# A change to a kernel

A Trainium2 kernel in raw Bass. Each change is traced through the code before it is run; then its result is given, and at the end why.

## The inputs

From the reference program:

~~~python
D_MODEL = 1024
BATCH = 1
SEQ = 256
DEPTH = 2
HEAD_DIM = 64
N_HEADS = D_MODEL // HEAD_DIM
SB_HEADS = N_HEADS // 4
DIL_HEADS = N_HEADS - SB_HEADS
DIL_PATTERNS = ((128, 1), (512, 4), (2048, 16))
DIL_GROUP_HEADS = DIL_HEADS // len(DIL_PATTERNS)
OUT_WIDTH = (SB_HEADS + DIL_GROUP_HEADS) * HEAD_DIM
BLOCK = 128
N_BUCKETS = 32
MAX_DISTANCE = 2048
D_FF = 2816
RWKV_HEAD = 64
RWKV_HEADS = D_MODEL // RWKV_HEAD
D_DECAY_LORA = 64
D_AAA_LORA = 64
D_GATE_LORA = 160
NORM_EPS = 1e-6
GN_EPS = 64e-5
NEG_INF = -1e30
N_EVEN = (DEPTH + 1) // 2
N_ODD = DEPTH // 2
GRID_W = 64
CTX_LEN = 256
Q_BLOCK = 128
ROPE_THETA = 10000.0
EPS = 1e-6
N_MOD = 6
N_BRANCH = 3
CONV_DIM = 512
CONV_WIDTH = 31
MLA_HEADS = 8
MLA_Q_RANK = 384
MLA_KV_RANK = 256
MLA_NOPE = 64
MLA_ROPE = 32
MLA_V = 64
MLA_QK = MLA_NOPE + MLA_ROPE
GQA_HEADS = 8
GQA_KV_HEADS = 2
GQA_HEAD_DIM = 64
GQA_GROUP = GQA_HEADS // GQA_KV_HEADS
FFN_CONV_WIDTH = 3
MLA_SCALE = MLA_QK ** -0.5
def setup_inputs(seed=0):
    out = dict(first_inputs(seed))
    for name, value in second_inputs(seed + 1).items():
        if name != "x":
            out[name + "_2"] = value
    return out
def setup_inputs(seed=0):
    import zlib
    import numpy as np
    out = dict(_drawn_inputs(seed))
    spreads = {}
    factors = {'attn_q_norm': 7.578,
     'attn_k_norm': 7.41,
     'rw_w1': 8.0,
     'rw_w2': 8.0,
     'rw_a1': 3.104,
     'rw_a2': 3.08,
     'rw_kk': 5.546,
     'rw_lnx_g': 2.925,
     'rw_lnx_b': 8.0,
     'ctx_2': 4.494,
     'b_mod_2': 5.698,
     'g_norm1_2': 8.0,
     'g_norm2_2': 3.517,
     'b_gate_2': 8.0,
     'conv_dw_b_2': 8.0,
     'conv_ln_g_2': 8.0,
     'conv_ln_b_2': 8.0,
     'g_q_a_2': 8.0,
     'w_q_b_2': 3.815,
     'g_kv_a_2': 8.0,
     'g_mla_q_2': 8.0,
     'g_mla_k_2': 8.0,
     'g_gqa_q_2': 8.0,
     'g_gqa_k_2': 8.0,
     'ffn_dw_b_2': 8.0}
    for name, (base, spread) in spreads.items():
        noise = np.random.default_rng([zlib.crc32(name.encode()), seed]).standard_normal(out[name].shape)
        drawn = base * np.exp(spread * noise) if base else spread * noise
        out[name] = __import__('jax').numpy.asarray(drawn.astype(out[name].dtype))
    for name, factor in factors.items():
        out[name] = (out[name] * factor).astype(out[name].dtype)
    return out
~~~

## The kernel

This version passes the check below. Parts that the changes do not touch are left out, as marked.

~~~python
from contextlib import ExitStack
import concourse.bass as bass
import concourse.mybir as mybir
import numpy as np
F32 = mybir.dt.float32
F32R = mybir.dt.float32r
BF16 = mybir.dt.bfloat16
ALU = mybir.AluOpType
ACT = mybir.ActivationFunctionType
AX_X = mybir.AxisListType.X
P = 128
D = 1024
KT = D // P
S = 256
# ... lines 15 to 36 left out
QUARTERS = 4
RING = 3
BLOCKS = 16
# ... lines 40 to 142 left out
class Weights:
# ... lines 144 to 146 left out
    def take(self, blocks=1):
        t, b = divmod(self.n, BLOCKS)
        if b == 0:
            self.pe.wait_ge(self.loaded[t % RING], 16 * (t // RING + 1))
            self.pending = t > 0
        self.n += blocks
        return self.ring[:, t % RING, b * P:(b + blocks) * P]
    def used(self, mm):
        if self.pending:
            mm.then_inc(self.freed, 1)
            self.pending = False
    def skip(self):
        self.n += -self.n % BLOCKS
def build(nc, d, out, ffn_tiles, stream_tiles):
    tiles = d["weights"].shape[0]
    ctx = ExitStack()
    with ctx:
# ... lines 164 to 187 left out
        def parts(name, at, *shape):
            return nc.alloc_sbuf_tensor_at(name, [P, *shape], F32R, offset=arena_at + 4 * at)
# ... lines 190 to 199 left out
        ps = ctx.enter_context(nc.psum_tensor("ps", [P, 8, 512], F32))
# ... lines 201 to 228 left out
        merged_parts = [parts("merged_high", 14336, 4, S), parts("merged_low", 10240, 4, S)]
# ... lines 230 to 262 left out
        LORA_TILE = ffn_tiles[2] + FTILES
# ... lines 264 to 267 left out
        T_first = [carve(16384 + 1024 * c, RW_HEADS, HD, parts=HD) for c in range(NT)]
# ... lines 269 to 283 left out
        root_parts = nc.alloc_sbuf_tensor_at("root_parts", [P, S], F32R, offset=rstd_at + 4 * 768)[0:ROOTS, :]
        qk_root = [std[0:ROOTS, i, 0:S] for i in range(2)]
        qk_inverse = [rstd[0:ROOTS, i, 0:S] for i in range(2)]
# ... lines 287 to 292 stand in the diff
        mod_part = carve(8192, 2 * MOD_GROUP, 2)
        gp = [carve(4096 + 1032 * i, 4, S + 2) for i in range(2)]
        tc = [carve(6160 + 1024 * i, 4, S) for i in range(2)]
# ... lines 296 to 325 left out
        STREAMS = [dict(i=0, x=cx, cond=1, layer=0, slot=0, rope=False, full=True, ready="c_ready", need=0),
                   dict(i=1, x=x[:], cond=0, layer=0, slot=S, rope=True, full=True, ready="x_ready", need=6),
                   dict(i=2, x=cx, cond=1, layer=1, slot=0, rope=False, full=False, ready="c_ready", need=2),
                   dict(i=3, x=x[:], cond=0, layer=1, slot=S, rope=True, full=True, ready="x_ready", need=8)]
        NORMS = {0: 6, 1: 8, 2: 10, 3: 11}
        FULL = {0: 0, 1: 1, 3: 2}
        HEADS = MH + GH
# ... lines 333 to 339 stand in the diff
            halves_first += len(t["halves"])
            t["ends"] = dict(enumerate((2, 4, 6, 8, 10, 11, 12, 14, 16, 18, 20) if t["full"] else (2, 3, 4, 5)))
            if t["full"]:
                t["ends"].update({19 + p: 22 + 2 * p for p in range(12)})
            t["mm"] = mm_first
            mm_first += MM_STREAM if t["full"] else MM_KEYS
        loaded = [sem(f"tile_loaded{i}") for i in range(RING)]
        mod_in = [sem(f"mod_loaded{i}") for i in range(2)]
# ... lines 348 to 354 stand in the diff
            gn_sum gn_mean gn_sq bonus_gated y_ready
            c_ready cond_in cond_ready mod_used mod_done w_high w_low h_high h_low half_high half_low half_used stream_h_high stream_h_low up_used conv_done silu_ready in_sq in_ss in_std in_normed glu_gated glu_in glu_sum glu_sq glu_ss glu_std glu_norm part_high part_low branch_sum
            mq_sq mq_ss q_summed mk_sq mk_ss mk_std mk_normed rot_m_done rot_used roped at_s at_max at_e at_p at_t at_pt at_o""".split()
# ... lines 358 to 361 left out
        def _(sp):
# ... lines 363 to 381 left out
            def behind_ffn(n):
                refill(ffn_tiles[n], min(FTILES, tiles - RING - ffn_tiles[n]), s["w_low"], 2 * n * FTILES + 2, 2)
            def behind_others(first, last):
                refill(first, last - first, s["freed"], first + 1, 1)
            def behind_halves(t):
                split = t["halves"]
# ... lines 388 to 398 left out
                upto = again
                while both(upto):
                    upto += 1
                refill(t["tile"] + again, upto - again, s["half_low"], t["half"] + split.index(2 * again) + 2, 2)
                return t["tile"] + upto
            for n in range(len(ffn_tiles)):
# ... lines 405 to 411 stand in the diff
            whole = out.rearrange("p (k t) -> p k t", k=KT)
            for q in range(QUARTERS):
                sp.wait_ge(s["x_ready"], 9 * QUARTERS + q + 1)
# ... lines 415 to 417 left out
        def _(pool):
            nc.gpsimd.memset(zero_row[:], 0.0).then_inc(s["zero_set"], 1)
            def ffn(n):
                if n == 0:
                    pool.wait_ge(s["const_loaded"], 16)
                if n == MOD_FFNS - 1:
                    pool.wait_ge(s["y_ready"], 1)
# ... lines 425 to 461 left out
            for p in range(QUARTERS):
                ms = slice(2 * p, 2 * p + 2)
                pool.wait_ge(s["mm_evac"], mm0 + 24 + p)
                nc.gpsimd.tensor_tensor(rw_bonus[:, ms, :], rw_bonus[:, ms, :], rw_g[:, ms, :], ALU.mult).then_inc(s["bonus_gated"], 1)
# ... lines 466 to 477 left out
        def _(pe):
# ... lines 479 to 507 left out
            def project_out(kt, rhs):
                for p in range(4):
# ... lines 510 to 513 left out
                    mm.then_inc(s["proj_ready"], 1)
            def ffn(n, h_need, ahead=None):
# ... lines 516 to 545 left out
                def first_gate():
                    for m in range(2):
                        pe.wait_ge(s["w_high"], 2 * u0 + m + 1)
                        into = ps[:, 0, m * S:(m + 1) * S]
# ... lines 550 to 565 left out
                def plain_gate():
                    into = [ps[:, 0, m * S:(m + 1) * S] for m in range(2)]
# ... lines 568 to 594 left out
                def down(t, i, buf, j, last=False):
# ... lines 596 to 600 left out
                    for r, m in order:
# ... lines 602 to 607 left out
                        opens = plain and isinstance(j, int) and j == r == m % 2 == 0
# ... lines 609 to 660 left out
            halves = [0]
            def split_block():
                opens = w.n % (BLOCKS // 2) == 0
                if opens:
                    pe.wait_ge(s["half_low"], halves[0] + 1)
                    w.pending = w.pending or w.n % BLOCKS == 0
                    halves[0] += 1
                b = w.n % (BLOCKS // 2) * P
                w.n += 1
                high, low = [half_parts[:, (halves[0] - 1) % 3, part, b:b + P] for part in range(2)]
                return high, low, opens
            def three(into, pairs_of_parts, opens, start, stop):
                for n, (stationary, moving) in enumerate(pairs_of_parts):
                    mm = pe.matmul(into, stationary, moving, start=start and n == 0, stop=stop and n == 2, skip_group_check=True)
                    if n == 0:
                        w.used(mm)
                    if n == 1 and opens:
                        mm.then_inc(s["half_used"], 1)
                return mm
# ... lines 680 to 682 left out
            def split_row():
                high, _, opens = split_block()
# ... lines 685 to 689 left out
            def split_one(blocks, among=None):
                free_bank()
                for m in blocks:
                    for k in range(KT):
                        high, low, opens = split_block()
# ... lines 695 to 703 left out
            def split_opening(i, filler=True):
                for m in range(2):
                    into = ps[:, mm_n[0] % 4, m * S:(m + 1) * S]
                    if m == 0:
                        free_bank()
                    blocks = [split_block() for _ in range(KT)]
# ... lines 710 to 716 left out
                    for k, (high, low, opens) in enumerate(blocks):
                        mm = pe.matmul(into, low, stream_high[:, k, :], start=False, stop=False, skip_group_check=True)
                        if opens:
                            mm.then_inc(s["half_used"], 1)
# ... lines 721 to 726 left out
            def attention():
# ... lines 728 to 739 left out
                mm.then_inc(s["sb_z"], 1)
# ... lines 741 to 743 left out
                def sums(i):
                    for m in range(6):
                        if m % 2 == 0:
                            pe.wait_ge(s["qk_sq"], 3 * i + m // 2 + 1)
# ... lines 748 to 756 left out
                pe.wait_ge(s["sb_neg"], 1)
# ... lines 758 to 761 left out
                pe.wait_ge(s["qk_normed"], 3)
                pe.wait_ge(s["sb_sp"], 1)
# ... lines 764 to 768 left out
                mm.then_inc(s["sb_cum"], 1)
                def value(g, steps):
                    for k in steps:
                        high, low, opens = split_row()
# ... lines 773 to 775 left out
                    if k == KT - 1:
                        mm.then_inc(s["v_ready"], 1)
# ... lines 778 to 783 left out
                pe.wait_ge(s["sb_arg"], 1)
# ... lines 785 to 793 left out
                def scores(js):
# ... lines 795 to 797 left out
                    for g in range(3):
                        for part in range(2):
                            for j in js:
                                at, r, hh = 1 + 3 * ((j + 1) % 2) + g, rows_of(j), GROUP * g + j
                                q, k = qk[r, 4 + hh // 2, :], qk[r, 10 + hh // 2, :]
                                if part == 0:
                                    pe.matmul(ps[:, at, 0:P], q[:, 0:P], k[:, 0:P], start=True, stop=True)
                                    continue
# ... lines 806 to 808 left out
                def turn(j):
                    pe.wait_ge(s["dl_p"], j + 1)
                    for g in range(3):
                        for c in range(3):
                            cols = slice(c * P, (c + 1) * P)
                            mm = pe.transpose(ps[:, 1 + 3 * ((j + 1) % 2) + g, cols], logit[:, j % 2, g, cols], C("ident"))
                    mm.then_inc(s["dl_t"], 1)
                def weigh(js):
                    for j in js:
                        pe.wait_ge(s["dl_pt"], j + 1)
                    for g in range(3):
                        for tt in range(NT):
                            for j in js:
                                o, c = ps[rows_of(j), 7, (j // 2) * S:(j // 2 + 1) * S], S + (GROUP * g + j) * HD
                                mm = pe.matmul(o[:, tt * P:S], val[:, tt, c:c + HD], probT[:, j % 2, g, tt * S:(S, SBW)[tt]], start=(g == tt == 0),
                                               stop=(g == 2 and tt == 1), skip_group_check=True)
                                if g == 2 and tt == 1:
                                    mm.then_inc(s["dl_o"], 1)
                pe.wait_ge(s["v_evac"], 1)
                pe.wait_ge(s["qk_normed"], 6)
# ... lines 829 to 841 left out
                pe.wait_ge(s["v_evac"], 2)
                weigh((0, 1))
                warm(0, 3)
                pe.wait_ge(s["sb_w"], 1)
                for two in ((0, 1), (2, 3)):
                    for tt in range(NT):
                        for i in two:
                            o = ps[rows_of(i), 0, (i // 2) * S:(i // 2 + 1) * S]
                            mm = pe.matmul(o[:, tt * P:S], val[:, tt, i * HD:(i + 1) * HD], z_abs[:, i, tt * S:(S, SBW)[tt]], start=(tt == 0), stop=(tt == 1),
                                           skip_group_check=True)
                mm.then_inc(s["sb_o"], 1)
                turn(2)
                turn(3)
# ... lines 855 to 861 stand in the diff
                        blocks = [split_block() for _ in range(4)]
                        if p or m:
                            for k, (high, low, opens) in enumerate(blocks):
                                xh, xl = [v[:, k, :] for v in merged_parts]
                                mm = three(into, ((high, xh), (high, xl), (low, xh)), opens, k == 0, k == 3)
# ... lines 867 to 873 stand in the diff
                            mm = pe.matmul(into, low, merged_parts[0][:, k, :], start=False, stop=False, skip_group_check=True)
                            if opens:
# ... lines 876 to 882 stand in the diff
                mm0 = mm_n[0]
                rows = [slice(0, HD), slice(HD, P)]
                heads = [[(2 * b + p % 2, p // 2) for p in range(4)] for b in range(NB)]
                in_turn = (0, 2, 1, 3)
                column = lambda m, half=0: slice(m * P + half * HD, m * P + P if half is None else m * P + (half + 1) * HD)
# ... lines 888 to 893 left out
                def narrow():
# ... lines 895 to 898 left out
                    for k in range(KT):
                        mm = pe.matmul(ps[:, 5, 0:S], w.take(), x[:, k, :], start=(k == 0), stop=(k == KT - 1))
                        w.used(mm)
                    mm.then_inc(s["mm_ready"], 2)
                    mm_n[0] += 2
                def widen_loras():
                    pe.wait_ge(s["mm_evac"], mm0 + 2)
                    for p in range(4):
                        if p == 3:
                            pe.wait_ge(s["mm_evac"], mm0 + 3)
                        for m in range(2):
                            block = w.take()
                            for half, bank in ((0, mm_n[0] % 4), (1, 4 + p)):
                                mm = pe.matmul(ps[:, bank, m * S:(m + 1) * S], block[rows[half]], lora[rows[half], 0, :], start=True, stop=True)
                            w.used(mm)
# ... lines 914 to 916 left out
                def widen_pair(src, rows, among=None):
                    pe.wait_ge(s["mm_evac"], mm_n[0] - 3)
                    for m in range(2):
                        for k, n in enumerate(rows):
                            mm = pe.matmul(ps[:, mm_n[0] % 4, m * S:(m + 1) * S], w.take()[0:n, :], src[0:n, k, :],
                                           start=(k == 0), stop=(k == len(rows) - 1))
                            w.used(mm)
                            if among is not None:
# ... lines 925 to 927 left out
                def project(i, p, halfway=None):
                    for m in range(2):
                        for k in range(KT):
                            if p == 0:
                                mixed_quarter(i, m, k)
                            mm = pe.matmul(ps[:, mm_n[0] % 4, m * S:(m + 1) * S], w.take(), mixed[i][:, k, :], start=(k == 0), stop=(k == KT - 1))
# ... lines 934 to 1071 left out
                def outputs(c, g):
                    pe.wait_ge(s["rw_us"], 2 * c + g + 1)
                    for n, two in enumerate(both_halves(g)):
                        for b, p, m, half in two:
                            pe.matmul(ps[rows[half], g, at(m)], Us[:, column(m, half)], Arb[c][b][:, p], start=(n == 0), stop=False, skip_group_check=True)
                        for b, p, m, half in two:
                            mm = pe.matmul(ps[rows[half], g, at(m)], rw_v[:, c, column(m, half)], Ark[c][b][:, p], start=False, stop=(c == 0),
                                           skip_group_check=True)
# ... lines 1080 to 1083 left out
                def state_update():
                    pe.wait_ge(s["rw_us"], 2)
                    for g in range(2):
                        for two in both_halves(g):
                            for b, p, m, half in two:
                                pe.matmul(ps[rows[half], 2, m * HD:(m + 1) * HD], b_tok[:, column(m, half)], Us[:, column(m, half)], start=True, stop=False,
                                          skip_group_check=True)
# ... lines 1091 to 1156 left out
                    widen_pair(g_lora, (P, P))
                pe.wait_ge(s["mm_evac"], mm_n[0] - 3)
                warm(mm_n[0] % 4, 1)
# ... lines 1160 to 1181 stand in the diff
                for m, rows in widths:
                    for k in range(kt):
                        mm = pe.matmul(ps[rows, mm_n[0] % 4, m * S:(m + 1) * S], w.take()[:, 0:rows.stop - rows.start], rhs(k),
                                       start=(k == 0), stop=(k == kt - 1))
                        w.used(mm)
# ... lines 1187 to 1195 left out
            def stream(t):
# ... lines 1197 to 1199 left out
                if i == 3:
                    latent_key_sums(STREAMS[2])
# ... lines 1202 to 1209 left out
                wv = [split_block() for _ in range(KT)]
                for tt in range(NT):
                    for k, (high, low, opens) in enumerate(wv):
                        xh, xl = [v[:, k, tt * P:(tt + 1) * P] for v in (stream_high, stream_low)]
                        mm = three(ps[:, mm_n[0] % 4, tt * S:tt * S + P], ((xh, high), (xl, high), (xh, low)), opens and tt == 0, k == 0, k == KT - 1)
# ... lines 1215 to 1336 left out
                def gate_blocks(first, last):
                    for at in range(first, last):
                        m, k = divmod(at, KT)
                        high, low, opens = split_block()
# ... lines 1341 to 1373 left out
                def branch(number, moving, behind=None):
                    pe.wait_ge(s["part_low"], 7 * n + number)
                    for p in range(4):
                        pe.wait_ge(s["mm_evac"], mm_n[0] - 3)
                        for m in range(2):
                            for k in range(4):
                                high, low, opens = split_block()
# ... lines 1381 to 1390 left out
                def out_product(p, m, k, block, opens):
                    high, low = block[0:2]
                    xh, xl = [v[:, k, :] for v in branch_parts]
                    into = ps[:, (mm_n[0] + p) % 4, m * S:(m + 1) * S]
# ... lines 1395 to 1403 left out
                for q in (2, 3):
# ... lines 1405 to 1407 left out
                    if q == 3:
                        mm.then_inc(s["half_used"], 1)
                    for k in (2 * q, 2 * q + 1):
                        mm = out_product(0, 1, k, lower[k], False)
                mm.then_inc(s["proj_ready"], 1)
                for p in range(1, 4):
# ... lines 1414 to 1418 left out
                    mm.then_inc(s["proj_ready"], 1)
# ... lines 1420 to 1433 left out
        def _(actv):
# ... lines 1435 to 1437 left out
            def squares(src, need, into):
                count = need[1]
                for p in range(QUARTERS):
# ... lines 1441 to 1444 left out
                    a(into[:, 2 * p:2 * p + 2, :], src[:, 2 * p:2 * p + 2, :], ACT.Square).then_inc(s["sq_ready"], 1)
# ... lines 1446 to 1532 left out
            halves = [0]
            def high_halves(t, upto):
                while halves[0] < t["half"] + upto:
                    u = halves[0]
                    tile, half = divmod(t["halves"][u - t["half"]], 2)
                    tile += t["tile"]
                    actv.wait_ge(loaded[tile % RING], 16 * (tile // RING + 1))
                    if u >= 3:
                        actv.wait_ge(s["half_used"], u - 1)
                    a(half_parts[:, u % 3, 0, :], ring[:, tile % RING, half * HALF:(half + 1) * HALF], ACT.Copy).then_inc(s["half_high"], 1)
                    halves[0] += 1
            def attention():
                t = FIRST
                for q in range(QUARTERS):
                    actv.wait_ge(s["h_ready"], QUARTERS + q + 1)
                    a(stream_high[:, 2 * q:2 * q + 2, :], h[:, 2 * q:2 * q + 2, :], ACT.Copy).then_inc(s["stream_h_high"], 1)
                def pair(p):
                    high_halves(t, 2 * p + 4)
                    if p >= 2:
                        actv.wait_ge(s["mm_ready"], p + 1)
                        a(sq_pair[:, p - 2, :], ps[:, p % 4, :], ACT.Square).then_inc(s["qk_sq"], 1)
# ... lines 1554 to 1577 left out
                actv.wait_ge(s["sb_z"], 1)
                a(z_abs, ps[:, 4:8, 0:SBW], ACT.Abs, scale=SCALE).then_inc(s["sb_abs"], 1)
                high_halves(t, 9)
                actv.wait_ge(s["sb_abs"], 1)
                link(a(z_abs, z_abs, ACT.Exp, scale=-1.0))
                pair(3)
                a(z_log, z_abs, ACT.Ln, bias=1.0).then_inc(s["sb_log"], 1)
# ... lines 1585 to 1589 left out
                high_halves(t, 19)
# ... lines 1591 to 1593 left out
                high_halves(t, 21)
                actv.wait_ge(s["v_ready"], 1)
                a(val[:, :, 0:512], ps[:, 0:2, :], ACT.Copy).then_inc(s["v_evac"], 1)
                actv.wait_ge(s["sb_arg"], 1)
                a(z_abs, z_log, ACT.Exp).then_inc(s["sb_w"], 1)
                take_bias(2)
                take_bias(3)
                high_halves(t, 23)
# ... lines 1602 to 1604 left out
                high_halves(t, 25)
                exponentials(1)
                turned(0)
                high_halves(t, 26)
                actv.wait_ge(s["v_ready"], 2)
                a(val[:, 0, 512:1024], ps[:, 0, :], ACT.Copy)
                a(val[:, 1, 512:1024], ps[:, 7, :], ACT.Copy).then_inc(s["v_evac"], 1)
                turned(1)
                exponentials(2)
# ... lines 1614 to 1623 stand in the diff
                def evac(dst, func, bias=0.0, last=True, rows=P, m=None, incs=1):
                    actv.wait_ge(s["mm_ready"], mm_n[0] + 1)
                    src = ps[0:rows, mm_n[0] % 4, :]
                    src = src.rearrange("p (m t) -> p m t", m=2) if m is None else src[:, m * S:(m + 1) * S]
# ... lines 1628 to 1767 left out
                a(y[:, 4:8, P:S], ps[:, 1, :].rearrange("p (m t) -> p m t", m=4), ACT.Copy).then_inc(s["rw_ys2"], 1)
                for p in range(4):
# ... lines 1770 to 1780 stand in the diff
                def step(j, buf, i, t, first=False):
                    def side_out(side, need, done):
# ... lines 1783 to 1794 left out
                ahead = STREAMS[t["i"] + 1] if t["i"] < 2 else None
# ... lines 1796 to 1816 left out
            def ahead(t):
                bank = mm_n[0] - t["mm"]
                if bank in t["ends"]:
                    high_halves(t, min(t["ends"][bank] + 2, 20 if bank <= 10 and t["full"] else len(t["halves"])))
            def stream(t):
                i, full, slot, l = t["i"], t["full"], t["slot"], t["layer"]
                def evac(dst, func=ACT.Copy, bias=0.0, last=True, rows=slice(0, P), cols=slice(0, 512), fold=2, square=None, squared=None, gain=None):
# ... lines 1824 to 1828 left out
                    if square is not None:
# ... lines 1830 to 1993 left out
        def _(dve):
            link = Link(dve, s["dve_step"])
            tt, ts, stt = nc.vector.tensor_tensor, nc.vector.tensor_scalar, nc.vector.scalar_tensor_tensor
# ... lines 1997 to 2003 left out
            def splitter(n):
# ... lines 2005 to 2020 left out
                def normed_low():
                    for q in range(QUARTERS):
                        ks = slice(2 * q, 2 * q + 2)
                        dve.wait_ge(s["normed_high"], QUARTERS * n + q + 1)
                        minus(normed_parts[:, 1, ks, :], h[:, ks, :], normed_parts[:, 0, ks, :]).then_inc(s["normed_low"], 1)
# ... lines 2026 to 2062 left out
            def ffn(n, h_need, then=None, ahead=None):
# ... lines 2064 to 2154 left out
                for b in range(4):
# ... lines 2156 to 2162 left out
                    stt(out=xb, in0=ps[:, 4 + b, :], scalar=0.5, in1=xb, op0=ALU.mult, op1=ALU.add).then_inc(s["x_ready"], 1)
            def add_projection(n):
                for p in range(4):
                    dve.wait_ge(s["proj_ready"], 4 * n + p + 1)
# ... lines 2167 to 2172 left out
            halves = [0]
            def lows(t, upto):
                while halves[0] < t["half"] + upto:
                    u = halves[0]
                    tile, half = divmod(t["halves"][u - t["half"]], 2)
                    dve.wait_ge(s["half_high"], u + 1)
                    stt(out=half_parts[:, u % 3, 1, :], in0=ring[:, (t["tile"] + tile) % RING, half * HALF:(half + 1) * HALF], scalar=1.0,
                        in1=half_parts[:, u % 3, 0, :], op0=ALU.mult, op1=ALU.subtract).then_inc(s["half_low"], 1)
                    halves[0] += 1
            def inverse_parts(root, inverse):
                low = slice(32, ROOTS)
                link(nc.vector.reciprocal(inverse, root))
                link(nc.vector.tensor_copy(root_parts, inverse))
                stt(out=root_parts[low], in0=inverse[low], scalar=1.0, in1=root_parts[low], op0=ALU.mult, op1=ALU.subtract)\
# ... lines 2187 to 2190 left out
            def attention():
                t = FIRST
# ... lines 2193 to 2195 left out
                for q in range(QUARTERS):
                    ks = slice(2 * q, 2 * q + 2)
                    dve.wait_ge(s["stream_h_high"], q + 1)
                    stt(out=stream_low[:, ks, :], in0=h[:, ks, :], scalar=1.0, in1=stream_high[:, ks, :], op0=ALU.mult, op1=ALU.subtract)\
# ... lines 2200 to 2204 left out
                def normed(i):
                    for p in range(3):
# ... lines 2207 to 2209 left out
                        stt(out=v, in0=v, scalar=V("k_norm" if i else "q_norm"), in1=ps[:, 5 + p, :], op0=ALU.mult, op1=ALU.mult).then_inc(s["qk_normed"], 1)
                def logits(j):
# ... lines 2212 to 2215 left out
                    link(stt(out=L, in0=ps[:, b:b + 3, 0:SBW], scalar=SCALE, in1=bias[:, 3 * j:3 * j + 3, :],
# ... lines 2217 to 2221 left out
                def shares(j):
                    L = logit[:, j % 2]
                    dve.wait_ge(s["dl_e"], j + 1)
                    link(nc.vector.reciprocal(den[:, j % 2], den[:, j % 2]))
                    ts(L[:, :, 0:P], L[:, :, 0:P], den[:, j % 2, 0:1], None, ALU.mult)
# ... lines 2227 to 2235 stand in the diff
                dve.wait_ge(s["sb_abs"], 1)
                zp = ps[:, 4:8, 0:SBW]
                ts(z_sp, zp, SCALE, 0.0, ALU.mult, ALU.max)
                lows(t, 9)
                for i in range(SB_HEADS):
                    ins = stt(out=z_neg[:, i, :], in0=ps[:, 4 + i, 0:SBW], scalar=SCALE, in1=neg, op0=ALU.mult, op1=ALU.add)
                    if i == SB_HEADS - 1:
                        ins.then_inc(s["sb_neg"], 1)
                lows(t, 11)
                dve.wait_ge(s["sb_log"], 1)
                dve.wait_ge(s["sb_neg"], 1)
# ... lines 2247 to 2250 left out
                ins.then_inc(s["sb_sp"], 1)
# ... lines 2252 to 2256 left out
                dve.wait_ge(s["sb_cum"], 1)
                tt(z_log, z_neg, ps[:, 4:8, 0:SBW], ALU.subtract).then_inc(s["sb_arg"], 1)
# ... lines 2259 to 2276 left out
                merged_low(0, 0)
                merged_low(1, 7)
                nc.vector.memset(den, 0.0).then_inc(s["merged_ready"], 1)
# ... lines 2280 to 2282 left out
            def rwkv(mm0):
# ... lines 2284 to 2287 left out
                parts = lambda v, n: v.rearrange("p (n t) -> p n t", n=n)
# ... lines 2289 to 2336 left out
                tt(cum, cum, mid.unsqueeze(2).broadcast_to((P, 2 * KT, P + 1)), ALU.subtract).then_inc(s["rw_pow"], 1)
# ... lines 2338 to 2362 left out
                for p in range(4):
# ... lines 2364 to 2367 left out
                    stt(out=AR_a[:, n, :], in0=AR_a[:, n, :], scalar=-1.0, in1=grow[:, n, 0:P], op0=ALU.mult, op1=ALU.mult).then_inc(s["rw_ab"], 1)
# ... lines 2369 to 2397 left out
                def masks(n):
# ... lines 2399 to 2401 left out
                    tt(Arb[c][b], by[:, :, P:S], wide("upto"), ALU.mult).then_inc(s["rwA_masked"], 1)
                    dve.wait_ge(s["rwA"], 2 * n + 2)
                    tt(Aak[b], ky[:, :, 0:P], wide("above"), ALU.mult)
                    tt(Ark[c][b], ky[:, :, P:S], wide("upto"), ALU.mult).then_inc(s["rwA_masked"], 1)
                rows_of = [slice(SMALL * r, SMALL * (r + 1)) for r in range(P // SMALL)]
# ... lines 2407 to 2415 left out
                def solution(c):
                    for g in range(2):
                        dve.wait_ge(s["top_C"], 4 * c + 2 + g + 1)
                        nc.vector.tensor_copy(Tt[c][0:HD, 8 * g:8 * g + 8, HD:P], parts(ps[0:HD, 6 + g, :], 8)).then_inc(s["top_T"], 1)
# ... lines 2420 to 2422 left out
                def outputs(c, g):
                    dve.wait_ge(s["rw_y"], 2 * c + g + 1)
                    nc.vector.tensor_copy(y[:, 4 * g:4 * g + 4, c * P:(c + 1) * P], parts(ps[:, g, :], 4)).then_inc(s["rw_ys"], 1)
# ... lines 2426 to 2436 left out
                for half, r in enumerate(rows):
                    ins = tt(S0[r, :, half * HD:(half + 1) * HD], parts(ps[r, 2, :], KT), s_scale[r, :].unsqueeze(2).broadcast_to((HD, KT, HD)), ALU.mult)
# ... lines 2439 to 2450 left out
                for p in range(4):
                    dve.wait_ge(s["gn_sum"], p + 1)
                    stt(out=pair(y, p), in0=ps[:, 4 + p, :], scalar=-1.0 / HD, in1=pair(y, p), op0=ALU.mult, op1=ALU.add).then_inc(s["gn_mean"], 1)
                def gated(p):
# ... lines 2455 to 2461 stand in the diff
                for p in range(4):
                    dve.wait_ge(s["table_spread"], 6 + 5 + p)
                    link.wait()
                    for m in (2 * p, 2 * p + 1):
                        link.mark(stt(out=y[:, m, :], in0=y[:, m, :], scalar=V("lnx_g", m), in1=ps[:, 4 + p, (m % 2) * S:(m % 2 + 1) * S],
                                      op0=ALU.mult, op1=ALU.mult))
                    dve.wait_ge(s["bonus_gated"], p + 1)
                    link.wait()
# ... lines 2470 to 2475 stand in the diff
                sc = 24 + KT
                link(stt(out=gain_mod.unsqueeze(2), in0=mod[l][:, sc:sc + KT, cond:cond + 1], scalar=1.0,
                         in1=vec[:, VCOL["g_norm2"] + KT * l:VCOL["g_norm2"] + KT * l + KT].unsqueeze(2), op0=ALU.add, op1=ALU.mult))
# ... lines 2479 to 2483 left out
                for k in range(KT):
                    ins = stt(out=h[:, k, :], in0=src[:, k, :], scalar=gain_mod[:, k:k + 1], in1=rstd[:, 0, 0:S], op0=ALU.mult, op1=ALU.mult)
                    if k % 2 == 1:
                        ins.then_inc(s["h_scaled"], 1)
            def conv_ffn(n, t):
# ... lines 2489 to 2494 left out
                def step(j, buf, i, t, first=False):
                    def taps(side):
                        for tap, q in [(tap, 2 * side + m) for tap in range(3) for m in range(2)]:
                            f = (22 if q < 2 else 0) + 2 * j + q % 2
                            src = gp[buf][:, q, tap:tap + S]
                            if tap == 0:
                                link.mark(ts(tc[buf][:, q, :], src, col(f + w_at), col(f + b_at), ALU.mult, ALU.add))
                                continue
                            dve.wait_ge(link.sem, link.loop + link.n - 1 + (q % 2 if tap == 2 else 0))
                            ins = stt(out=tc[buf][:, q, :], in0=src, scalar=col(f + w_at + 44 * tap), in1=tc[buf][:, q, :],
# ... lines 2505 to 2511 left out
                    opens = first and t == 1
                    low(2 if opens else t, i)
                    dve.wait_ge(s["up_used"], at + j + 1)
                    taps(1)
                    if not opens:
# ... lines 2517 to 2584 left out
            def open_ahead(t):
# ... lines 2586 to 2588 left out
                for q in range(QUARTERS):
                    ks = slice(2 * q, 2 * q + 2)
                    tt(h[:, ks, :], scaled_x[:, ks, :], rstd[:, 1:2, 0:S].broadcast_to((P, 2, S)), ALU.mult).then_inc(s["h_scaled"], 1)
                shifted_low(t["layer"], t["cond"], 0, stream_high, stream_low, "stream_h_high", t["i"] + 1, "stream_h_low")
                lows(t, 2)
            def stream(t, mm):
# ... lines 2595 to 2616 left out
                def depthwise_conv(blocks, taps=range(TAPS)):
                    for tap in taps:
                        for b in blocks:
# ... lines 2620 to 2623 left out
                            dve.wait_ge(link.sem, link.n - len(blocks) + 1 + (blocks.index(b) if tap == TAPS - 1 else 0))
# ... lines 2625 to 2705 left out
                def row_max(j):
# ... lines 2707 to 2709 left out
                    stt(out=m, in0=m, scalar=-1.0, in1=q_scale[:, 2 * j:2 * j + 2], op0=ALU.mult, op1=ALU.mult).then_inc(s["at_max"], 1)
# ... lines 2711 to 2773 left out
                nc.vector.memset(rden, 0.0).then_inc(s["merged_ready"], 1)
                for p in range(4):
# ... lines 2776 to 2778 left out
                    dve.wait_ge(s["proj_ready"], 4 * (2 + n) + p + 1)
# ... lines 2780 to 2833 left out
def pack_weights(a):
    out, ffn_tiles, stream_tiles = [], [], []
    def at_ffn():
        ffn_tiles.append(sum(len(b) for b in out) // BLOCKS)
# ... lines 2838 to 2857 left out
    for l, full in ((0, True), (0, True), (1, False), (1, True)):
# ... lines 2859 to 2887 left out
def kernel(**inputs):
# ... lines 2889 to 2893 left out
    weights, ffn_tiles, stream_tiles = pack_weights(a)
# ... lines 2895 to 2905 left out
~~~

## The check

Each version is built for the chip and then run in the instruction-level simulator with its race detector on. The run must end, and the outputs must be finite and agree with the reference within bounds. A version can fail by a data race, a semaphore race, a deadlock, NaN or inf, wrong values, a read of memory that it has not written, or a refusal by the build. The simulator fills memory that was never written with NaN and refuses most reads of bytes that still belong to an earlier tile.

## Change 1, to the kernel above

~~~diff
--- before.py
+++ after.py
@@ -287,6 +287,7 @@
         gn_square = carve(16416, KT, S)
         spread = [parts("spread_table", 2048, D)[0:ROOTS, :], parts("spread_ones", 20480, D)[0:ROOTS, :]]
         y = h
+        y_parts = [parts("y_high_home", 4096, KT, S), parts("y_low_home", 6144, KT, S)]
         mod_w = [carve(4096, MOD_GROUP, D), carve(11752, MOD_GROUP, D)]
         cond_row = [carve(7168, D), carve(17896, D)]
         mod_prod = carve(14824, MOD_GROUP, D)
@@ -333,7 +334,8 @@
         MM_STREAM, MM_KEYS = 43, 8
         mm_first = 8 + 27
         FIRST = dict(halves=[*range(28)], half=0, tile=ffn_tiles[0] + FTILES)
-        halves_first = len(FIRST["halves"])
+        CLOSE = dict(halves=[*range(8)], half=len(FIRST["halves"]), tile=ffn_tiles[3] - 4, full=False)
+        halves_first = len(FIRST["halves"]) + len(CLOSE["halves"])
         for t in STREAMS:
             t["halves"] = [*range(20), *range(25, 69)] if t["full"] else [*range(5)]
             t["half"], t["tile"] = halves_first, stream_tiles[t["i"]]
@@ -348,7 +350,7 @@
         NAMES = """freed const_loaded x_loaded gate_scaled normed_high normed_low squares_added zero_set act_step dve_step pool_step
             sq_ready ss_ready std_ready h_ready x_ready gate_ready up_ready gate_used act_ready last_act down_done bank_done h_scaled
             mm_ready mm_evac proj_ready side_in bias_mm bias_row bias_out bias_ready flip_ready flip_used
-            v_ready v_evac qk_sq qk_normed merged_high merged_low sb_z sb_abs sb_log sb_sp sb_neg sb_cum sb_arg sb_w sb_o merged_ready
+            v_ready v_evac qk_sq qk_normed mixed_high mixed_low sb_z sb_abs sb_log sb_sp sb_neg sb_cum sb_arg sb_w sb_o merged_ready
             dl_s dl_max dl_e dl_p dl_t dl_pt dl_o out_done
             kept_h mix_ready rw_pow rw_decay rw_factor rw_factors rw_sq table_ss table_sqrt table_inverse table_spread rw_r_out rw_rk rw_side bonus_sum bonus_done
             bonus_biased rw_turned rw_v_turned rwA rwA_copied rwA_masked rw_ab diag_kept small_done small_zero small_spread top_B top_Bs top_C top_T rw_x rw_xs rw_u rw_us rw_y rw_s rw_ys rw_ys2 rw_s0
@@ -405,7 +407,7 @@
                 behind_ffn(n)
                 after = ffn_tiles[n] + FTILES
                 upto = ffn_tiles[n + 1] if n + 1 < len(ffn_tiles) else tiles - RING
-                for t in [FIRST] * (n == 0) + [t for t in STREAMS if after <= t["tile"] < upto]:
+                for t in [FIRST] * (n == 0) + [CLOSE] * (n == 2) + [t for t in STREAMS if after <= t["tile"] < upto]:
                     behind_others(after, t["tile"])
                     after = behind_halves(t)
                 behind_others(after, upto)
@@ -855,7 +857,7 @@
                 pe.wait_ge(s["dl_pt"], 3)
                 warm(4, 3)
                 weigh((2, 3))
-                pe.wait_ge(s["merged_low"], 1)
+                pe.wait_ge(s["mixed_low"], 1)
                 for p in range(4):
                     for m in range(2):
                         into = ps[:, p, m * S:(m + 1) * S]
@@ -867,7 +869,7 @@
                             continue
                         for k, (high, low, opens) in enumerate(blocks):
                             if k % 2 == 0:
-                                pe.wait_ge(s["merged_high"], k // 2 + 1)
+                                pe.wait_ge(s["mixed_high"], k // 2 + 1)
                             mm = pe.matmul(into, high, merged_parts[0][:, k, :], start=(k == 0), stop=False, skip_group_check=True)
                             w.used(mm)
                         for k, (high, low, opens) in enumerate(blocks):
@@ -876,7 +878,7 @@
                                 mm.then_inc(s["half_used"], 1)
                         for k, (high, low, opens) in enumerate(blocks):
                             if k % 2 == 0:
-                                pe.wait_ge(s["merged_low"], k // 2 + 1)
+                                pe.wait_ge(s["mixed_low"], k // 2 + 1)
                             mm = pe.matmul(into, high, merged_parts[1][:, k, :], start=False, stop=(k == 3), skip_group_check=True)
                     mm.then_inc(s["proj_ready"], 1)
             def rwkv():
@@ -1160,22 +1162,32 @@
                 spread_pairs((0, 1, 2))
                 pe.wait_ge(s["mm_evac"], mm_n[0])
                 warm(mm_n[0] % 4, 3)
-                for q in range(3):
-                    pe.wait_ge(s["y_ready"], q + 1)
+                for q in range(QUARTERS):
+                    pe.wait_ge(s["mixed_high"], 2 + q + 1)
                     if q == 1:
                         spread_pairs((3,))
-                    for m in range(KT):
-                        for k in (2 * q, 2 * q + 1):
-                            mm = pe.matmul(ps[:, m // 2, (m % 2) * S:(m % 2 + 1) * S], w.take(), y[:, k, :], start=(k == 0 and m % 2 == 0), stop=False,
-                                           skip_group_check=True)
-                            w.used(mm)
-                pe.wait_ge(s["y_ready"], 4)
-                for m in range(KT):
-                    for k in (6, 7):
-                        mm = pe.matmul(ps[:, m // 2, (m % 2) * S:(m % 2 + 1) * S], w.take(), y[:, k, :], start=False, stop=(k == 7), skip_group_check=True)
-                        w.used(mm)
-                    if m % 2 == 1:
-                        mm.then_inc(s["proj_ready"], 1)
+                    for half in range(2):
+                        ms = range(4 * half, 4 * half + 4)
+                        blocks = [(m, k, *split_block()) for m in ms for k in (2 * q, 2 * q + 1)]
+                        into = lambda m: ps[:, m // 2, (m % 2) * S:(m % 2 + 1) * S]
+                        if q == half == 0:
+                            for m, k, high, low, opens in blocks:
+                                mm = pe.matmul(into(m), high, y_parts[0][:, k, :], start=(k == 0 and m % 2 == 0), stop=False, skip_group_check=True)
+                                w.used(mm)
+                            for m, k, high, low, opens in blocks:
+                                mm = pe.matmul(into(m), low, y_parts[0][:, k, :], start=False, stop=False, skip_group_check=True)
+                                if opens:
+                                    mm.then_inc(s["half_used"], 1)
+                            pe.wait_ge(s["mixed_low"], 2 + 1)
+                            for m, k, high, low, opens in blocks:
+                                pe.matmul(into(m), high, y_parts[1][:, k, :], start=False, stop=False, skip_group_check=True)
+                            continue
+                        pe.wait_ge(s["mixed_low"], 2 + q + 1)
+                        for m, k, high, low, opens in blocks:
+                            yh, yl = [v[:, k, :] for v in y_parts]
+                            mm = three(into(m), ((high, yh), (high, yl), (low, yh)), opens, k == 0 and m % 2 == 0, k == KT - 1)
+                            if k == KT - 1 and m % 2 == 1:
+                                mm.then_inc(s["proj_ready"], 1)
                 w.skip()
             def one(widths, kt, rhs):
                 pe.wait_ge(s["mm_evac"], mm_n[0] - 3)
@@ -1614,10 +1626,10 @@
                 exponentials(3)
                 turned(2)
                 actv.wait_ge(s["sb_o"], 1)
-                a(merged_parts[0][:, 0:2, :], ps[:, 0, :].rearrange("p (m t) -> p m t", m=2), ACT.Copy).then_inc(s["merged_high"], 1)
+                a(merged_parts[0][:, 0:2, :], ps[:, 0, :].rearrange("p (m t) -> p m t", m=2), ACT.Copy).then_inc(s["mixed_high"], 1)
                 turned(3)
                 actv.wait_ge(s["dl_o"], GROUP)
-                a(merged_parts[0][:, 2:4, :], ps[:, 7, :].rearrange("p (m t) -> p m t", m=2), ACT.Copy).then_inc(s["merged_high"], 1)
+                a(merged_parts[0][:, 2:4, :], ps[:, 7, :].rearrange("p (m t) -> p m t", m=2), ACT.Copy).then_inc(s["mixed_high"], 1)
                 high_halves(t, 28)
             def rwkv(h_need):
                 mm0 = mm_n[0]
@@ -1770,11 +1782,22 @@
                     actv.wait_ge(s["gn_mean"], p + 1)
                     a(gn_square[:, 2 * p:2 * p + 2, :], y[:, 2 * p:2 * p + 2, :], ACT.Square).then_inc(s["gn_sq"], 1)
                 evac(rw_g[:, 0:2, :], ACT.Copy)
+                high_halves(CLOSE, 3)
                 actv.wait_ge(s["table_ss"], 4)
                 a(head_root, ps[0:ROOTS, 4, 0:S], ACT.Sqrt, bias=GN_EPS, scale=1.0 / HD).then_inc(s["table_sqrt"], 1)
                 evac(rw_g[:, 2:4, :], ACT.Copy)
                 evac(rw_g[:, 4:6, :], ACT.Copy)
                 evac(rw_g[:, 6:8, :], ACT.Copy)
+                def high_outputs(q):
+                    actv.wait_ge(s["y_ready"], q + 1)
+                    a(y_parts[0][:, 2 * q:2 * q + 2, :], y[:, 2 * q:2 * q + 2, :], ACT.Copy).then_inc(s["mixed_high"], 1)
+                high_outputs(0)
+                high_outputs(1)
+                high_halves(CLOSE, 4)
+                high_outputs(2)
+                high_halves(CLOSE, 6)
+                high_outputs(3)
+                high_halves(CLOSE, 8)
             def conv_ffn(n, t):
                 base, at = n * FPAIRS, (n - 4) * FPAIRS
                 high, _ = splitter(n)
@@ -2227,9 +2250,9 @@
                     ts(L[:, :, P:SBW], L[:, :, P:SBW], den[:, j % 2, 1:2], None, ALU.mult).then_inc(s["dl_p"], 1)
                 def merged_low(i, bank):
                     ms = slice(2 * i, 2 * i + 2)
-                    dve.wait_ge(s["merged_high"], i + 1)
+                    dve.wait_ge(s["mixed_high"], i + 1)
                     stt(out=merged_parts[1][:, ms, :], in0=ps[:, bank, :].rearrange("p (m t) -> p m t", m=2), scalar=1.0, in1=merged_parts[0][:, ms, :],
-                        op0=ALU.mult, op1=ALU.subtract).then_inc(s["merged_low"], 1)
+                        op0=ALU.mult, op1=ALU.subtract).then_inc(s["mixed_low"], 1)
                 lows(t, 6)
                 distance_bias()
                 lows(t, 8)
@@ -2455,7 +2478,13 @@
                     dve.wait_ge(s["gn_sq"], p + 1)
                     dve.wait_ge(s["mm_evac"], mm0 + 24 + p)
                     link.mark(tt(pair(y, p), pair(y, p), pair(rw_g, p), ALU.mult))
+                def low_outputs(q):
+                    ks = slice(2 * q, 2 * q + 2)
+                    dve.wait_ge(s["mixed_high"], 2 + q + 1)
+                    stt(out=y_parts[1][:, ks, :], in0=y[:, ks, :], scalar=1.0, in1=y_parts[0][:, ks, :], op0=ALU.mult, op1=ALU.subtract)\
+                        .then_inc(s["mixed_low"], 1)
                 gated(0)
+                lows(CLOSE, 3)
                 dve.wait_ge(s["table_sqrt"], 4)
                 inverse_parts(head_root, head_inverse)
                 gated(1)
@@ -2470,6 +2499,10 @@
                     tt(pair(y, p), pair(y, p), pair(rw_bonus, p), ALU.add).then_inc(s["y_ready"], 1)
                     if p < 2:
                         gated(p + 2)
+                    low_outputs(p)
+                    if p in (1, 2):
+                        lows(CLOSE, 3 + p)
+                lows(CLOSE, 8)
                 first_low(3)
                 add_projection(1)
             def mod_norm(n, src, l, cond):
~~~

### Trace

1. The diff, hunk by hunk.
 - `y_parts`: two F32R arena tensors of KT*S = 2048 words per partition, at words 4096 to 6144 and 6144 to 8192.
 - `CLOSE`: eight halves, `half` = 28, tile `ffn_tiles[3] - 4`; `halves_first` becomes 36.
 - `merged_high` and `merged_low` become `mixed_high` and `mixed_low`, in NAMES and the attention lines.
 - SP: `[CLOSE] * (n == 2)` joins the refill loop.
 - PE: the output projection of `rwkv` takes `split_block` halves, three products each, into banks 0 to 3, with `half_used` and `proj_ready`.
 - ACT: `high_halves(CLOSE, 3)`, then `high_outputs` 0 to 3 with `high_halves` to 4 and 6 between them and to 8 after them.
 - DVE: `low_outputs`, and `lows(CLOSE, ...)` to 3, 4, 5 and 8.

2. Block order. The old loops took weights by quarter q, then m in 0..7, then k in (2q, 2q+1). The new ones take q, half, m in `range(4*half, 4*half+4)`, then the same k pair. For q=1, half=1 that is m=4..7 with k=2,3, as before. Each list holds 8 blocks, one half of a tile; 4*2*8 = 64 blocks fill four tiles, and 8 halves agree with `range(8)`. The order is unchanged.

3. Do the 64 blocks start on a tile edge, so that `w.n % 8 == 0` opens each list? Before them come projections of 3*64, `widen_loras` with 8, four `widen_pair` calls over (P, P) with 16, and the narrow projections. The printed narrow loop takes 8, and further takes fall in left-out lines; with 24 in all the total is 240, fifteen tiles. The edge therefore depends partly on unseen lines, and no fault is taken from it.

4. Renamed semaphores. Attention increments `mixed_high` twice (banks 0 and 7) and `mixed_low` twice in `merged_low`. The new waits are `2 + q + 1`, so 3 for q=0 and 6 for q=3, matching four further increments by `high_outputs` and `low_outputs`. Each semaphore has one incrementing engine, ACT for high and DVE for low, so a count names one prefix of that engine's increments. The counts agree.

5. The slot protocol of `half_parts`, which has three slots, `u % 3`. ACT writes half u only after `if u >= 3: actv.wait_ge(s["half_used"], u - 1)`. PE increments `half_used` once per opened half, in the new projection in `three` (`if n == 1 and opens`) or in the opening form's low products. TensorE matmuls complete in program order, as the Trainium skill's TensorE page states, so the increment of half h shows half h-1 read to its end. For u the slot was last held by u-3, freed when half u-2 opens; that is value u-1. The guard is exact: with e halves opened, ACT may write halves up to e+1, a count of e+2.

 This fits the passing code: `ahead` asks for `t["ends"][bank] + 2`, and attention asks for 26 before the four output halves (24 to 27) open.

6. Value of `half_used` when the new code begins. FIRST has halves 0..27. The output projection of attention takes 4*2*4 = 32 blocks, halves 24..27, and the printed end of that function only adds `proj_ready` before `def rwkv()`. So the value is 28, one per half. Some attention increments stand in left-out lines, but an extra one there would break the exact guard of step 5, and none is printed.

7. `high_halves(CLOSE, 3)` by hand. The loop is `while halves[0] < t["half"] + upto`, so halves[0] runs from 28 while below 31.
 - u=28: tile C, half 0; wait `half_used >= 27`; 28 suffices.
 - u=29: tile C, half 1; wait `>= 28`; 28 suffices.
 - u=30: tile C+1, half 0; wait `>= 29`; the value is 28.

 So the third trip needs one more increment. Slot 30 % 3 = 0 was held by half 27, and only the opening of half 28 proves half 27 read.

8. Can PE open half 28 meanwhile? The increment sits in the q == half == 0 branch, on the `low` product of the opening block. In program order before it comes `pe.wait_ge(s["mixed_high"], 2 + q + 1)`, which is 3. The value is 2 after attention. The third increment comes from `high_outputs(0)`, which ACT issues after `high_halves(CLOSE, 3)` and three evacuations of `rw_g`. ACT is stopped at u=30, and its queue is in order. Hence ACT waits for PE's `half_used` 29, and PE waits for ACT's `mixed_high` 3.

9. Could another engine break the circle? Only ACT increments `mixed_high`, and only PE increments `half_used` in printed lines. DVE runs `gated(0)`, then `lows(CLOSE, 3)`, whose third trip waits `half_high >= 31`, the very copy ACT cannot issue. The next ACT line, the `Sqrt` that gives the fourth `table_sqrt`, is also behind the stop, so `head_inverse`, the spread table and `y_ready` never come either. PE is likely held even earlier, at `spread_pairs` or at the `mm_evac` wait, because the later `rw_g` evacuations are also behind it. Nothing outside these three can advance, and timing does not matter.

10. The loads are not the cause: tile C+1 needs `freed` from the tile before C starting, the gate widening, which PE begins before ACT's first `rw_g` evacuation can pass. Later requests would fit: `high_halves(CLOSE, 4)` ends at u=31 and waits for 30, meaning half 29 opened, reached once `mixed_low` 3 arrives after `high_outputs(0)`. Only the first request is one half too far.

11. Remaining places. `y_parts` is F32R in SBUF, written by an ACT copy and a DVE subtract, and read as moving operands, like `merged_parts`. Whether words 4096 to 8192 are dead by then turns on arena names in left-out lines. In the bank pairs, `start` is given only for k=0 on even m, so the odd m opens with its bits already cleared; the Trainium skill's PSUM page says a start clears the whole bank's bits, and here it comes first. `proj_ready` is incremented four times, on m=1,3,5,7 at q=3, as `add_projection(1)` expects.

12. Weighing. The circle in steps 7 and 8 is certain on every schedule and is met before any `y_parts` access, so possible arena overlaps come later. The forecast is a hang: ACT at `half_used >= 29`, with PE and DVE behind it. The remaining doubt is an unseen extra increment of `half_used`.

Verdict before the run: it deadlocks (chance of passing: 5 in 100).

### Result

The version deadlocked.

~~~text
DeadlockException: Deadlock detected!
simulate(): machine quiescent with 44 timeline(s) still parked — deadlock:
  core 0 I-14862: parked on SemWait { wait: SyncWait { sync_type: semaphore, id: 219, ant_name: Some("half_used"), wait_mode: sem_ge_imm, wait_value: Some(29), wait_reg: None }, receive_overhead_ns: 8 }
  core 0 I-18306: parked on SemWait { wait: SyncWait { sync_type: semaphore, id: 217, ant_name: Some("half_high"), wait_mode: sem_ge_imm, wait_value: Some(31), wait_reg: None }, receive_overhead_ns: 7 }
[cut]
~~~

## Trying a fix

Steps 7 to 9 found this: ACT, parked on `half_used` 29, is at u=30 in `high_halves(CLOSE, 3)`; DVE, parked on `half_high` 31, is in `lows(CLOSE, 3)`. With the guard as it stands, both first requests must stop at 2. Pool's early `y_ready` wait likely frees `y_parts` words too soon.

~~~diff
--- before.py
+++ after.py
@@ -424,5 +424,5 @@
                     pool.wait_ge(s["const_loaded"], 16)
                 if n == MOD_FFNS - 1:
-                    pool.wait_ge(s["y_ready"], 1)
+                    pool.wait_ge(s["proj_ready"], 8)
                     pool.dma_start(cx.rearrange("p k t -> p (k t)"), d["ctx"]).then_inc(s["side_in"], 16)
                     pool.dma_start(rope, d["rope"]).then_inc(s["side_in"], 16)
@@ -1783,5 +1783,5 @@
                     a(gn_square[:, 2 * p:2 * p + 2, :], y[:, 2 * p:2 * p + 2, :], ACT.Square).then_inc(s["gn_sq"], 1)
                 evac(rw_g[:, 0:2, :], ACT.Copy)
-                high_halves(CLOSE, 3)
+                high_halves(CLOSE, 2)
                 actv.wait_ge(s["table_ss"], 4)
                 a(head_root, ps[0:ROOTS, 4, 0:S], ACT.Sqrt, bias=GN_EPS, scale=1.0 / HD).then_inc(s["table_sqrt"], 1)
@@ -2485,5 +2485,5 @@
                         .then_inc(s["mixed_low"], 1)
                 gated(0)
-                lows(CLOSE, 3)
+                lows(CLOSE, 2)
                 dve.wait_ge(s["table_sqrt"], 4)
                 inverse_parts(head_root, head_inverse)
~~~

Halves 28 and 29 need `half_used` 27 and 28; half 30 now follows `high_outputs(1)`, when PE can open half 28. The later requests trace through without a circle. `mod_w[0]` and `cond_row[0]` start at words 4096 and 7168, inside `y_parts`; `proj_ready` 8 comes after their last read. Arena tenants and the homes of `half_parts` in left-out lines remain the main risk, so a hidden race is possible. Chance of passing: 60 in 100.

The patched version passed the check.

The pass confirms that two halves fit before `high_outputs(0)`; the patched version was not run on a chip. The last two hunks, on ACT and DVE, cure the fault and give up the early third half. The Pool hunk guesses at left-out lines: the overlapping words are printed, their writers are not. Untested alone, it adds order: Pool's `ctx` and `rope` loads, and what follows them in its queue, wait for the projection.

## Why change 1 failed

The deciding rule comes from the code: an in-order queue must not wait for an increment that depends on its own later instruction. Before the change, a printed request such as `t["ends"][bank] + 2` stayed within the two halves past the opened count that the guard allows, and no rwkv projection block went through `half_parts`. A chip would hang on the same circle (not run).

The trace in hindsight. One clause is too strong: step 7 says that only the opening of half 28 proves half 27 read. The rwkv `mm_ready` that ACT had already awaited proves it too, since TensorE completes matmuls in order; the forecast does not depend on this, as the guard waits for `half_used` alone. Apart from that clause, steps 5 to 8 hold and decided the case. The doubt about an unseen `half_used` increment is settled by the first message. Step 3 rested on left-out lines for the tile edge, which the patched version leaves as it was and passes with. Step 11 left the arena words open. The pass shows no fault there with Pool's later wait in place, but the deadlock came before any `y_parts` access and no message showed a race on them, so it does not show that the wait was needed. Step 9's remark on where PE is held stays likely.

To carry over. When a change requests prefetched halves ahead of a new consumer, compare the last request's guard with the count the previous consumer leaves, and check that the missing increment does not depend on a later instruction of the requesting engine.
